# A change to a kernel

A Trainium2 kernel in raw Bass. Each change is traced through the code before it is run; then its result is given, and at the end why.

## The inputs

From the reference program:

~~~python
D_MODEL = 1024
BATCH = 1
SEQ = 256
DEPTH = 2
GRID_W = 64
CTX_LEN = 256
D_MIX = D_MODEL
GROUP_W = D_MIX // 4
GLA_HEADS = 4
GLA_DV = GROUP_W // GLA_HEADS
GLA_DK = GLA_DV // 2
GLA_QK_W = GLA_HEADS * GLA_DK
GLA_GATE_RANK = 16
GLA_GATE_NORM = 16.0
GLA_CHUNK = 64
CONF_WIDTH = 31
SC_WIDTH = 3
POOL_WINDOWS = (2, 4, 8, 16)
POOL_GROUPS = 4
POOL_GW = GROUP_W // POOL_GROUPS
N_GROUPS = 4
EXPERTS_PER_GROUP = 8
N_EXPERTS = N_GROUPS * EXPERTS_PER_GROUP
TOP_K_INNER = 2
D_EXPERT = D_MODEL // 2
MOE_BLOCK = 256
NORM_EPS = 1e-6
IN_SPLITS = (GLA_QK_W, GLA_QK_W, GROUP_W, GROUP_W, GLA_GATE_RANK, GLA_GATE_RANK,
             2 * GROUP_W, GROUP_W, GROUP_W, GROUP_W, GROUP_W)
N_IN = 2 * GLA_QK_W + 2 * GLA_GATE_RANK + 8 * GROUP_W
kernel_name = 'hybrid_parallel_group_flow_block'
_drawn_inputs = setup_inputs
def setup_inputs(seed: int = 0) -> dict:
    key = jax.random.key(seed)
    keys = iter(jax.random.split(key, 32))
    def rnd(shape, scale):
        return jax.random.normal(next(keys), shape, jnp.float32) * scale
    L, D = DEPTH, D_MODEL
    return {
        'x': rnd((BATCH, SEQ, D), 1.0),
        'c': rnd((BATCH, D), 1.0),
        'ctx': rnd((BATCH, CTX_LEN, D), 1.0),
        'c_ctx': rnd((D,), 1.0),
        'w_mod': rnd((L, D, 6 * D), 0.5 * D ** -0.5),
        'b_mod': rnd((L, 6 * D), 0.02),
        'g_norm1': 1.0 + rnd((L, D), 0.05),
        'g_norm2': 1.0 + rnd((L, D), 0.05),
        'w_in': rnd((L, D, N_IN), D ** -0.5),
        'gla_w_gate_f': rnd((L, GLA_GATE_RANK, GLA_QK_W), GLA_GATE_RANK ** -0.5),
        'gla_b_gate_f': rnd((L, GLA_QK_W), 0.1),
        'gla_w_gate_b': rnd((L, GLA_GATE_RANK, GLA_QK_W), GLA_GATE_RANK ** -0.5),
        'gla_b_gate_b': rnd((L, GLA_QK_W), 0.1),
        'gla_g_out': 1.0 + rnd((L, GROUP_W), 0.05),
        'conf_w_dw': rnd((L, CONF_WIDTH, GROUP_W), CONF_WIDTH ** -0.5),
        'conf_b_dw': rnd((L, GROUP_W), 0.02),
        'conf_ln_g': 1.0 + rnd((L, GROUP_W), 0.05),
        'conf_ln_b': rnd((L, GROUP_W), 0.02),
        'sc_w_dw': rnd((L, SC_WIDTH, GROUP_W), SC_WIDTH ** -0.5),
        'pool_w': rnd((L, POOL_GROUPS, POOL_GW, POOL_GW), POOL_GW ** -0.5),
        'pool_scale': 1.0 + rnd((L, GROUP_W), 0.1),
        'w_out': rnd((L, D_MIX, D), D_MIX ** -0.5),
        'router_w_group': rnd((L, D, N_GROUPS), D ** -0.5),
        'router_b_group': rnd((L, N_GROUPS), 0.01),
        'router_w_expert': rnd((L, D, N_EXPERTS), D ** -0.5),
        'router_b_expert': rnd((L, N_EXPERTS), 0.01),
        'expert_w_in': rnd((L, N_EXPERTS, D, 2 * D_EXPERT), D ** -0.5),
        'expert_w_out': rnd((L, N_EXPERTS, D_EXPERT, D), D_EXPERT ** -0.5),
        'g_final': 1.0 + rnd((D,), 0.05),
    }
def setup_inputs(seed=0):
    import zlib
    import numpy as np
    out = dict(_drawn_inputs(seed))
    spreads = {}
    factors = {'c_ctx': 2.983,
     'gla_w_gate_f': 2.752,
     'gla_b_gate_f': 5.475,
     'gla_w_gate_b': 3.403,
     'gla_b_gate_b': 8.0,
     'gla_g_out': 5.184,
     'conf_b_dw': 5.134,
     'conf_ln_g': 5.796,
     'conf_ln_b': 21.34,
     'router_b_group': 14.404,
     'router_b_expert': 21.91,
     'pool_scale': 3.177}
    for name, (base, spread) in spreads.items():
        noise = np.random.default_rng([zlib.crc32(name.encode()), seed]).standard_normal(out[name].shape)
        drawn = base * np.exp(spread * noise) if base else spread * noise
        out[name] = jnp.asarray(drawn.astype(out[name].dtype))
    for name, factor in factors.items():
        out[name] = (out[name] * factor).astype(out[name].dtype)
    return out
~~~

## The kernel

This version passes the check below. Parts that the changes do not touch are left out, as marked.

~~~python
import numpy as np
from contextlib import ExitStack
import concourse.bass as bass
from concourse import mybir
ALU = mybir.AluOpType
ACT = mybir.ActivationFunctionType
F32 = mybir.dt.float32
BF16 = mybir.dt.bfloat16
I32 = mybir.dt.int32
U32 = mybir.dt.uint32
AX_X = mybir.AxisListType.X
P = 128
D = 1024
KT = D // P
DEPTH = 2
SEQ = 256
CTX = 256
XT_TILES = SEQ // P
TILES = (SEQ + CTX) // P
# ... lines 20 to 36 left out
NE = NG * EPG
# ... lines 38 to 40 left out
BLK = 32
QTR = D // 4
MAX_BLOCKS = 64
# ... lines 44 to 50 left out
PADW = 8
PX = GRID_W + 2 * PADW
POOL_X = ROWS * PX
POOL_N = POOL_X + CTX + 2 * PADW
def layer_tiles(l):
    return XT_TILES if l == DEPTH - 1 else TILES
CONST_COLS = {}
def _const_layout():
    at = 0
# ... lines 60 to 66 stand in the diff
CONST_N = _const_layout()
INV = CONST_COLS["inv"][0]
def constants():
    c = np.zeros((P, CONST_N), np.float32)
    def put(name, v):
        a, n = CONST_COLS[name]
        c[:, a:a + n] = v
    j, i = np.arange(P)[:, None], np.arange(P)[None, :]
# ... lines 75 to 87 left out
    put("tok1", P * np.arange(TILES)[None, :] + j + 1)
    put("qrow", j // BLK - 4)
    put("rev4", NG - np.arange(NG)[None, :])
    put("rev32", NE - np.arange(NE)[None, :])
    thr = np.tile(BLK * np.arange(16.0), (P, 2, 1))
    thr[:, 0, 0] = -1.0
    thr[0:3, 1, 0] = -1.0
    put("thr", thr.reshape(P, 32))
    put("expert", j)
# ... lines 97 to 102 stand in the diff
        return np.clip(t + win // 2, 0, length) - np.clip(t - win // 2, 0, length)
    for g, win in enumerate(WINDOWS):
        parts = slice(64 * (g % 2), 64 * (g % 2) + 64)
        for r in range(ROWS):
            inv[parts, g // 2, r * PX + PADW:r * PX + PADW + GRID_W] = 1.0 / counts(GRID_W, win)
        inv[parts, g // 2, POOL_X + PADW:POOL_X + PADW + CTX] = 1.0 / counts(CTX, win)
    put("inv", inv.reshape(P, -1))
    return c
def gla_steps(l):
    nt = layer_tiles(l)
# ... lines 113 to 139 left out
    jobs = []
# ... lines 141 to 143 left out
        elif name in ("modT", "nextT"):
# ... lines 145 to 147 left out
        elif name in ("rms", "modu"):
# ... lines 149 to 154 left out
def psum_jobs(l, opened=False):
    nt = layer_tiles(l)
    jobs = []
# ... lines 158 to 179 left out
    jobs += [(("kv", t, par), "D") for t in (2, 3, 0, 1) for par in range(2)]
    jobs += scan_jobs(l, opened)
    more = l + 1 < DEPTH
# ... lines 183 to 189 stand in the diff
           ("lists",): 2,           ("tables",): 3}
class PsumJobs:
    def __init__(self, jobs):
        self.keys = [k for k, _ in jobs]
        self.readers = [c for _, c in jobs]
        self.at = {k: i for i, k in enumerate(self.keys)}
# ... lines 196 to 204 left out
        self.next = 0
# ... lines 206 to 235 left out
def build(nc, t_in, out):
    ctx = ExitStack()
    with ctx:
        def sb(name, shape, dt=F32):
            return ctx.enter_context(nc.sbuf_tensor(name, shape, dt))
        def sem(name):
            return ctx.enter_context(nc.semaphore(name))
        SLOT = 4 * D
        ring = sb("ring", [P, 6 * SLOT])
        X = sb("resid", [P, TILES, D])
        gates = sb("gates", [P, 2, D])
        actT = sb("actT", [P, KT * TILES * P])
        work = sb("work", [P, 6144])
        states = sb("states", [P, SLOT])
# ... lines 250 to 271 left out
        gtab = sb("gtab", [P, MAX_BLOCKS + 4], I32)
# ... lines 273 to 277 left out
        banks = ctx.enter_context(nc.psum_tensor("bank", [P, 8, 512], F32))
        PS = [banks[:, i, :] for i in range(8)]
        hd = nc.dram_tensor("h_rows", [4 * TILES * P, QTR], F32, kind="Internal").ap()
        gd = nc.dram_tensor("gate_rows", [2 * 2 * DEPTH, D], F32, kind="Internal").ap()
        def const(name, parts=P):
            a, n = CONST_COLS[name]
            return cst[0:parts, a:a + n]
# ... lines 285 to 287 left out
        def bc(ap, axis, n):
            v = ap.unsqueeze(axis)
            shape = list(v.shape)
            shape[axis] = n
            return v.broadcast_to(shape)
        ident = const("ident")
        ones = const("ones")
        slot = [ring[:, s * SLOT:(s + 1) * SLOT] for s in range(6)] + [states[:, :], work[:, 6144 - SLOT:], actT[:, :]]
# ... lines 296 to 307 left out
        scm = scp
        qbd = scb
        S = states[:, :].rearrange("p (i c n) -> p i c n", i=2, c=NCH)
# ... lines 311 to 319 stand in the diff
        raw = msb[:, 0:256]
        xeT = msb[:, 256:512].rearrange("p (i n) -> p i n", i=2)
        sil = msb[:, 512:640].rearrange("p (i n) -> p i n", i=2)
# ... lines 323 to 330 left out
        sm = Small()
        ss = sm(TILES)
        rstd = sm(TILES)
        sso = sm(TILES * HEADS)
        ro = sm(TILES * HEADS)
        warm = sm(1)
        dec = sm(2 * NCH).rearrange("p (i c) -> p i c", i=2)
        mt = sm(2 * KT).rearrange("p (v k) -> p v k", v=2)
# ... lines 339 to 345 stand in the diff
        place = sm(2 * TILES).rearrange("p (j t) -> p j t", j=2)
        l32 = [work[:, 2048 + 128 * i:2176 + 128 * i].rearrange("p (t n) -> p t n", t=TILES) for i in range(6)]
        nbrep = work[:, 2816:2944]
        at_place = gates[0:NE, 0, 0:PLACES]
        tabf = [work[:, 2944 + 64 * i:3008 + 64 * i] for i in range(2)]
        lgT = work[:, 3072:3584]
        mine = [lgT[:, 256 * j:256 * (j + 1)].rearrange("p (t s) -> p t s", t=TILES) for j in range(2)]
        first = work[:, 2048:2304].rearrange("p (t s) -> p t s", t=TILES)
        inblk = work[:, 3584:4096].rearrange("p (n b) -> p n b", b=MAX_BLOCKS)
        oneh = work[:, 4096:5120].rearrange("p (n s) -> p n s", s=P)
        rows2 = work[:, 5120:6144].rearrange("p (n w b) -> p n w b", w=2, b=MAX_BLOCKS)
        made, read_a, read_d = sem("made"), sem("read_a"), sem("read_d")
# ... lines 358 to 371 left out
        s_dve, s_act, s_pool = sem("vector_step"), sem("scalar_step"), sem("pool_step")
# ... lines 373 to 395 left out
        s_hd = sem("h_rows_stored")
# ... lines 397 to 402 left out
        s_tab = sem("gather_table_ready")
        s_iota = sem("iota_loaded")
        b_names = ("indices", "staged", "transposed", "tokens_ready", "hidden", "hidden_sb", "hidden_T", "silu",
# ... lines 406 to 411 stand in the diff
        s_mark = sem("pool_goes_on")
        s_paced = sem("stream_goes_on")
# ... lines 414 to 417 left out
        jobs = PsumJobs([j for l in range(DEPTH) for j in psum_jobs(l)])
        jobs.lay_out([k for l in range(DEPTH) for k, _ in psum_jobs(l, opened=True)])
# ... lines 420 to 428 left out
        def take(eng, l, *key):
            i = jobs.at[(l,) + key]
            eng.wait_ge(made, i + 1)
            return PS[jobs.where[(l,) + key]]
        def done(ins, who, l, *key):
            i = jobs.at[(l,) + key]
            jobs.taken[who].append(i)
            assert jobs.taken[who] == sorted(jobs.taken[who]) and jobs.upto[i][who] == len(jobs.taken[who]), key
            return ins.then_inc(read_a if who == "A" else read_d, 1)
        def got(eng, who, l, *key):
            eng.wait_ge(read_a if who == "A" else read_d, jobs.upto[jobs.at[(l,) + key]][who])
# ... lines 440 to 464 left out
        def state_in(d, c):
            n = ORDER[d].index(c)
# ... lines 467 to 472 stand in the diff
            logit = take(dve, l, "routerT")[:, 0:nt * (NE + NG)].rearrange("p (t n) -> p t n", t=nt)
            lg, le = logit[:, :, NE:], logit[:, :, 0:NE]
            gm, cm, dv, e2, den, pg, v1, v2 = [small_t(z) for z in rr]
            d4, e4, c4, o4 = [big_t(z) for z in r4]
            rev4, rev32 = bc(const("rev4"), 1, nt), bc(const("rev32"), 1, nt)
            link(red(gm, lg, ALU.max))
            ins = tt(d4, lg, bc(gm, 2, NG), ALU.subtract)
# ... lines 480 to 488 left out
            got(dve, "D", l, "routerT")
            for top, (v, oh) in enumerate(((v1, oh1), (v2, oh2))):
                link(red(v, lm, ALU.max))
                link(tt(t1, lm, bc(v, 2, NE), ALU.subtract))
                link(stt(t2, t1, 0.0, rev32, ALU.is_ge, ALU.mult))
                link(red(cm, t2, ALU.max))
                link(tt(oh, t2, bc(cm, 2, NE), ALU.is_equal))
                if top == 0:
                    link(stt(lm, oh, -4.0 * BIG, lm, ALU.mult, ALU.add))
# ... lines 498 to 504 stand in the diff
            ins = ts(cnt[0:NE, 0:16], thr, bank[0:NE, 0:1], None, ALU.is_lt)
            done(ins, "D", l, "cnt")
            got(dve, "D", l, "cnt")
            link(red(cnt[0:NE, 16:17], cnt[0:NE, 0:16], ALU.add))
            ts(nbrep[0:NE, :], const("ones", NE), cnt[0:NE, 16:17], None, ALU.mult).then_inc(s_nb, 1)
            bank = take(dve, l, "pos")
# ... lines 511 to 513 left out
            done(ins, "D", l, "pos")
            got(dve, "D", l, "pos")
            red(pos[:, 0, 0:nt], t1, ALU.add)
            link(red(pos[:, 1, 0:nt], t2, ALU.add))
            at, bk, sl = [z[:, :, 0:nt] for z in (pos, blk, place)]
            for j in range(2):
# ... lines 520 to 525 stand in the diff
                                bank[0:1, 0:2 * NE].rearrange("p (a e) -> p a e", a=2))
                done(dve.tensor_copy(xtab[0:1, 3 * PLACES:3 * PLACES + 1], bank[0:1, 2 * NE:2 * NE + 1]), "D", l, "blocks")
                got(dve, "D", l, "blocks")
                dve.sem_inc(s_xt, 1)
            else:
                done(dve.tensor_copy(ahead_of[0:NE, :], bank[0:NE, 0:2]), "D", l, "blocks")
                got(dve, "D", l, "blocks")
                ts(at_place, const("block", NE)[:, 0:PLACES], ahead_of[0:NE, 0:1], cnt[0:NE, 0:1], ALU.is_equal,
# ... lines 534 to 559 left out
            if not more:
                bank = take(dve, l, "lists")
                done(dve.tensor_copy(xrow[0:1, 0:3 * PLACES + 2], bank[0:1, 0:3 * PLACES + 2]), "D", l, "lists")
# ... lines 563 to 566 left out
                ts(empty, row(count_at), 0.0, None, ALU.is_equal)
                link(ts(row(turns), row(turns), 1.0 / 3, 1.0 / 3, ALU.mult, ALU.add))
                stt(pad, const("block", 1)[:, 0:PLACES], row(in_all), empty, ALU.add, ALU.mult)
                link(ts(row(turns), row(turns), 12582912.0, -12582912.0, ALU.add, ALU.add))
                tt(row(count_at), row(count_at), empty, ALU.add)
                link(ts(row(turns), row(turns), 2.0, None, ALU.max))
                tt(row(first_at), row(first_at), pad, ALU.add)
                link(stt(row(in_all), row(turns), 3.0, row(in_all), ALU.mult, ALU.add))
# ... lines 575 to 583 stand in the diff
            if l + 1 < DEPTH:
                for h in range(2):
                    quarter(l + 1, 2 + h, l, "nextT", 1, h)
        def blocks_before(eng, at):
            return eng.value_load(xtab[0:1, bass.ds(at, 1)], min_val=1, max_val=MAX_BLOCKS)
        def blocks_in_all(eng):
            return eng.value_load(xtab[0:1, 3 * PLACES:3 * PLACES + 1], min_val=6, max_val=MAX_BLOCKS)
        def blocks_of(eng, at):
            n = eng.value_load(xtab[0:1, bass.ds(at + PLACES, 1)], min_val=1, max_val=SEQ * 2 // BLK)
            first = eng.value_load(xtab[0:1, bass.ds(at, 1)], min_val=0, max_val=MAX_BLOCKS)
# ... lines 594 to 598 left out
        def load_modulation(eng, l):
            b = t_in["b_mod"][l].rearrange("(i p k) -> p i k", p=P, k=KT)
            eng.dma_start(bmod[:, :, :], b).then_inc(s_mpar[l], 16)
            eng.dma_start(gnorm[:, :], t_in["g_norm2"][l].rearrange("(p k) -> p k", k=KT)).then_inc(s_mpar[l], 16)
        def load_params(eng, l):
            n = 0
            def ld(o, i):
                nonlocal n
                eng.dma_start(o, i).then_inc(s_par[l], 16)
                n += 1
            row = lambda name: t_in[name][l:l + 1, :]
            ld(vecs[0:CONF_K, :], t_in["conf_w_dw"][l])
            ld(vecs[V_CB:V_CB + 1, :], row("conf_b_dw"))
            ld(vecs[V_LG:V_LG + 1, :], row("conf_ln_g"))
            ld(vecs[V_LB:V_LB + 1, :], row("conf_ln_b"))
            ld(vecs[V_SC:V_SC + SC_K, :], t_in["sc_w_dw"][l])
            ld(vecs[V_PS:V_PS + 1, :], row("pool_scale"))
            ld(wgate[0:RANK, 0:QK_W], t_in["gla_w_gate_f"][l])
            ld(wgate[RANK:2 * RANK, QK_W:2 * QK_W], t_in["gla_w_gate_b"][l])
            ld(wgate[2 * RANK:2 * RANK + 1, 0:QK_W], row("gla_b_gate_f"))
            ld(wgate[2 * RANK:2 * RANK + 1, QK_W:2 * QK_W], row("gla_b_gate_b"))
            ld(gout[:, :], row("gla_g_out").broadcast_to([P, GROUP_W]))
            for g in range(4):
                h = 64 * (g % 2)
                ld(poolw[h:h + 64, g // 2, h:h + 64], t_in["pool_w"][l, g])
            ld(wre[:, :, :], t_in["router_w_expert"][l].rearrange("(p k) n -> p k n", k=KT))
            ld(wrg[:, :, :], t_in["router_w_group"][l].rearrange("(p k) n -> p k n", k=KT))
            for g in (0, 64):
                ld(rbias[g:g + NE, :], t_in["router_b_expert"][l:l + 1, :].rearrange("o n -> n o"))
                ld(rbias[g + NE:g + NE + NG, :], t_in["router_b_group"][l:l + 1, :].rearrange("o n -> n o"))
            assert n == N_PAR, n
        xg_clear = []
        block = ctx.enter_context(nc.Block())
        @block.sync
        def _(sp):
            sp.dma_start(craw[:, 0, :], t_in["c"][0].rearrange("(p k) -> p k", k=KT)).then_inc(s_c, 16)
            sp.dma_start(craw[:, 1, :], t_in["c_ctx"].rearrange("(p k) -> p k", k=KT)).then_inc(s_c, 16)
            sp.dma_start(X[:, 0:XT_TILES, :], t_in["x"][0].rearrange("(t p) d -> p t d", p=P)).then_inc(s_in[0], 16)
            sp.dma_start(X[:, XT_TILES:, :], t_in["ctx"][0].rearrange("(t p) d -> p t d", p=P)).then_inc(s_in[1], 16)
            for l in range(DEPTH):
                for local, key in enumerate(stream(l)):
                    s, _ = chunks.where[key]
                    n = key[2]
                    if local >= (2 if l else 6):
                        sp.wait_ge(slot_ready[chunks.where[stream(l)[local - 2]][0]],
                                   chunks.where[stream(l)[local - 2]][1])
                    if local >= 4:
                        before = max(i for i in range(local) if stream_slots(l)[i] == s)
                        sp.wait_ge(made, jobs.at[last_use(stream(l)[before])] + 1)
                    elif l:
# ... lines 649 to 651 left out
                        if s == 2:
                            sp.wait_ge(b_out[l - 1], of_29 + 0)
                        else:
                            sp.wait_ge(b_hid[l - 1], (of_29 if s < 2 else of_30) + 0)
                        sp.sem_inc(s_paced, 1)
                    dst = slot_view(key)
                    if key[1] == "mod" and n < 4:
                        src = wmod[key[0]][:, :, 0:2 * D].rearrange("p k (i q c) -> p k i q c", i=2, q=4)[:, :, :, n, :]
                        dst = dst.rearrange("p k (i c) -> p k i c", i=2)
# ... lines 661 to 666 left out
                    if key == (0, "win", 0):
                        first_win = dst, src
                        dst, src = dst[:, 0:4, :], src[:, 0:4, :]
                    sp.dma_start(dst, src).then_inc(slot_ready[s], 16)
                    if key == (0, "mod", 1):
                        dst, src = first_win
                        sp.dma_start(dst[:, 4:, :], src[:, 4:, :]).then_inc(s_win0, 16)
                def expert_chunk(e, c, s):
                    if c == 2:
                        src = ewout[bass.ds(e + NE * l, 1), :, :, :].rearrange("o p k n -> (o p) k n")
                        dst = slot[s].rearrange("p (k n) -> p k n", k=4)
                    else:
                        src = ewin[bass.ds(e + NE * l, 1), c, :, :].rearrange("o p n -> (o p) n")
                        dst = slot[s]
                    sp.dma_start(dst, src).then_inc(slot_ready[s], 16)
# ... lines 682 to 688 stand in the diff
                    if s == 5 or key == (l, "wout", 0):
# ... lines 690 to 696 stand in the diff
                    elif s == 6:
# ... lines 698 to 705 stand in the diff
                    sp.dma_start(gfin, t_in["g_final"].rearrange("(o d) -> o d", o=1).broadcast_to([P, D])).then_inc(s_gf, 16)
                def refill(at, j):
                    gone = blocks_before(sp, at - 2)
                    e = at if l + 1 < DEPTH else expert_at(sp, at)
                    for c in range(3):
                        sp.wait_ge((b_scA, b_hid, b_out)[c][l], gone + 0)
                        sp.sem_inc(s_paced, 1)
                        expert_chunk(e, c, expert_slot(j, c))
                sp.wait_ge(s_xt, l + 1)
# ... lines 715 to 720 left out
            for t in range(XT_TILES):
                sp.wait_ge(s_fin, t + 1)
                sp.dma_start(out[0, t * P:(t + 1) * P, :], X[:, t, :]).then_inc(s_out, 16)
            sp.wait_ge(s_out, 16 * XT_TILES)
        @block.gpsimd
        def _(pool):
            steps = [0]
            def link(ins):
                steps[0] += 1
                ins.then_inc(s_pool, 1)
                pool.wait_ge(s_pool, steps[0])
# ... lines 732 to 735 left out
            for l in range(DEPTH):
# ... lines 737 to 744 left out
                def load_gates():
                    pool.wait_ge(s_gs, 16 * (2 * l + 1))
                    row = 4 * l
                    pool.dma_start(gates[:, 0:vs, :], bc(gd[row:row + vs, :], 0, P)).then_inc(s_gb, 16)
                def load_expert_gates():
                    pool.wait_ge(s_gs, 16 * (2 * l + 2))
                    row = 4 * l + 2
                    for g in range(4):
                        pool.dma_start(egate[BLK * g:BLK * (g + 1), 0:vs, :],
                                       bc(gd[row:row + vs, QTR * g:QTR * (g + 1)], 0, BLK)).then_inc(s_eg5, 16)
# ... lines 755 to 765 left out
                for m in range(2):
# ... lines 767 to 770 left out
                    inv = const("inv").rearrange("p (m n) -> p m n", m=2)[:, m, :]
# ... lines 772 to 785 left out
                    pool.sem_inc(s_pdiff, 1)
                for t in range(nt):
                    for d in range(2):
# ... lines 789 to 791 left out
                        pool.tensor_tensor(qbd[:, d, 0:2 * P].rearrange("p (h i) -> p h i", h=2),
                                           bc(qdT[:, d, t * P:(t + 1) * P], 1, 2), bc(const("pair"), 2, P),
# ... lines 794 to 798 left out
                    if t == nt - 1:
                        store_gates(5)
                        load_expert_gates()
# ... lines 802 to 807 stand in the diff
                pool.memset(ye[0], 0.0).then_inc(s_pool, 1)
                steps[0] += 1
                pool.memset(sel, 0.0).then_inc(b_sel[l], 1)
                pool.sem_inc(b_t1[l], 1)
                pool.wait_ge(s_res, sum(LAYER_T[:l + 1]))
                pool.wait_ge(s_pool, steps[0])
                rows_h = hd[0:4 * nt * P, :]
                def gather(b, k):
                    pool.tensor_copy(gidx[:, b:b + 1], gtab[:, bass.ds(k, 1)]).then_inc(b_idx[l], 1)
                    pool.wait_ge(b_idx[l], k - 1)
                    pool.sem_inc(s_mark, 1)
# ... lines 819 to 822 left out
                def stage(b, k):
                    pool.wait_ge(b_t1[l], k + 1)
                    pool.sem_inc(s_mark, 1)
                    pool.tensor_copy(xs, xg[:, b, :]).then_inc(b_xs[l], 1)
                    pool.wait_ge(b_xs[l], k + 1)
                    pool.sem_inc(s_mark, 1)
                for b in range(2):
# ... lines 830 to 837 stand in the diff
                for b in range(2):
                    gather(b, b + 2)
                pool.wait_ge(s_xt, l + 1)
# ... lines 841 to 844 left out
                        pool.wait_ge(b_gath[l][b], i * 16)
                        stage(b, i * 2 + b)
                        gather(b, i * 2 + b + 2)
# ... lines 848 to 857 stand in the diff
            def link(ins):
                steps[0] += 1
                ins.then_inc(s_act, 1)
                act.wait_ge(s_act, steps[0])
            def copy(o, i, func=ACT.Copy, **kw):
                return act.activation(o, i, func, **kw)
# ... lines 864 to 884 left out
            def root_of_squares(l, n, t):
                if n == 1:
                    act.wait_ge(s_res, sum(LAYER_T[:l]) + t + 1)
                elif l and t < LAYER_T[l - 1]:
                    act.wait_ge(s_comb, 2 * l - 1 + (t // 2 if LAYER_T[l - 1] == TILES else t))
                    act.wait_ge(s_gend, l)
                scratch = xn[:, t, :] if n else work[:, 4096 + 1024 * (t % 2):5120 + 1024 * (t % 2)]
                link(act.activation(scratch, X[:, t, :], ACT.Square, accum_out=ss[:, t:t + 1]))
                copy(rstd[:, t:t + 1], ss[:, t:t + 1], ACT.Sqrt, bias=const("eps"), scale=1.0 / D).then_inc(s_ss, 1)
            def norm(l, tiles):
                for t in range(tiles):
                    if l == 0 and t % XT_TILES == 0:
                        act.wait_ge(s_in[t // XT_TILES], 16)
                    root_of_squares(l, 0, t)
            def second_norm(l, t):
                root_of_squares(l, 1, t)
                act.wait_ge(s_rstd, norm_base(l, 1) + t + 1)
                act.activation(xn[:, t, :], X[:, t, :], ACT.Copy, scale=rstd[:, t:t + 1]).then_inc(s_xn, 1)
# ... lines 903 to 921 left out
            for l in range(DEPTH):
# ... lines 923 to 975 left out
                copy(flat, flat, ACT.Ln, bias=1.0).then_inc(s_lab, 1)
                got(act, "D", l, "mean")
                copy(sg[:, :, 0:N], glu[:, :, 0:N], ACT.Square).then_inc(s_sq, 1)
# ... lines 979 to 1015 left out
                def squares(t):
# ... lines 1017 to 1023 left out
                    copy(so, so, ACT.Sqrt, bias=const("eps"), scale=1.0 / DV).then_inc(s_ro, 1)
# ... lines 1025 to 1034 left out
                for g in range(2):
                    rows = slice(64 * g, 64 * g + NE + NG)
                    ins = copy(lgT[0:NE + NG, 0:N].rearrange("p (u g i) -> p g u i", g=2, i=P)[:, g, :, :],
                               bank[rows, 0:N // 2].rearrange("p (u i) -> p u i", i=P), ACT.Identity,
                               bias=rbias[rows, :])
                done(ins, "A", l, "router")
# ... lines 1041 to 1064 stand in the diff
                    gate_T = PS[2][:, 0:256].rearrange("p (i n) -> p i n", i=2)[:, :, 0:2 * BLK]
                    copy(sil, gate_T, ACT.Silu).then_inc(b_sil[l], 1)
                act.activation(warm, const("eps"), ACT.Sqrt)
            norm(DEPTH, XT_TILES)
        @block.tensor
        def _(pe):
            mm = pe.matmul
# ... lines 1072 to 1147 left out
            for l in range(DEPTH):
# ... lines 1149 to 1408 left out
                mm(bank[:, 0:nt * NE].rearrange("p (t e) -> p t e", t=nt), nbrep[0:NE, :],
                   bc(const("before32", NE), 1, nt), start=False, stop=True, skip_group_check=True).then_inc(made, 1)
                bank = open_(l, "blocks")
                if l + 1 < DEPTH:
                    mm(bank[0:1, 0:NE], nbrep[0:NE, 0:1], const("before", NE)[:, 0:NE], start=True, stop=True)
                    mm(bank[0:1, NE:2 * NE], nbrep[0:NE, 0:1], const("ident", NE)[:, 0:NE], start=True, stop=True)
                    ins = mm(bank[0:1, 2 * NE:2 * NE + 1], nbrep[0:NE, 0:1], const("ones", NE)[:, 0:1], start=True,
                             stop=True)
                else:
                    before = const("before", NE)[:, 0:NE]
                    mm(bank[0:NE, 0:1], before, cnt[0:NE, 0:1], start=True, stop=True)
                    ins = mm(bank[0:NE, 1:2], before, nbrep[0:NE, 0:1], start=True, stop=True)
                ins.then_inc(made, 1)
                if l + 1 < DEPTH:
# ... lines 1423 to 1429 stand in the diff
                            ins = mm(bank[BLK * g:BLK * (g + 1), 0:QTR], first[:, t, BLK * b:BLK * (b + 1)],
                                     htok[:, t, QTR * g:QTR * (g + 1)], start=t == 0, stop=t == nt - 1)
                    ins.then_inc(made, 1)
                if l + 1 < DEPTH:
                    mod_T(l, 1, "next")
                def tokens_T():
                    for i in range(2):
                        ins = tr(PS[0][:, i * P:(i + 1) * P], xs[:, i * P:(i + 1) * P], ident)
                    ins.then_inc(b_t1[l], 1)
# ... lines 1439 to 1441 left out
                pe.wait_ge(b_xs[l], 1)
                tokens_T()
                if l + 1 == DEPTH:
                    pe.wait_ge(s_onl, 1)
                    bank = open_(l, "lists")
                    for i, v in enumerate((ahead_of[0:NE, 1:2], nbrep[0:NE, 0:1], const("expert", NE))):
                        mm(bank[0:1, PLACES * i:PLACES * (i + 1)], v, at_place, start=True, stop=True)
                    mm(bank[0:1, 3 * PLACES:3 * PLACES + 1], nbrep[0:NE, 0:1], const("ones", NE)[:, 0:1], start=True,
                       stop=True)
                    mm(bank[0:1, 3 * PLACES + 1:3 * PLACES + 2], cnt[0:NE, 0:1], const("ones", NE)[:, 0:1], start=True,
                       stop=True).then_inc(made, 1)
                pe.wait_ge(s_oneh, l + 1)
                bank = open_(l, "tables")
                for i in range(2 * nt):
# ... lines 1456 to 1462 stand in the diff
                def hidden(h, s):
                    w = slot[s].rearrange("p (k n) -> p k n", k=4)
                    for k in range(4):
                        c = 4 * h + k
                        for g in range(4):
                            q = slice(BLK * g, BLK * (g + 1))
                            ins = mm(PS[1][q, 0:256], xeT[:, c % 2, BLK * (c // 2):BLK * (c // 2 + 1)],
# ... lines 1470 to 1491 left out
                whole = nt == XT_TILES
                if whole:
                    pe.wait_ge(b_ye[l], 1)
                    pe.wait_ge(b_sel[l], 1)
                    scatter(0, True)
                pe.wait_ge(s_xt, l + 1)
                def expert(e, j, landed):
                    s0, s1, s2 = [expert_slot(j, c) for c in range(3)]
                    n, first = blocks_of(pe, e)
                    with pe.Fori(0, n) as b:
                        k = first + b
# ... lines 1503 to 1505 left out
                        pe.wait_ge(b_ye[l], k + 1)
                        pe.wait_ge(b_sel[l], k + 1)
# ... lines 1508 to 1513 stand in the diff
                        tokens_T()
                        pe.wait_ge(b_raw[l], k + 1)
                        hidden_T()
                        if not whole:
# ... lines 1518 to 1531 left out
                pe.wait_ge(b_ye[l], count + 1)
                pe.wait_ge(b_sel[l], count + 1)
# ... lines 1534 to 1543 left out
        def _(dve):
# ... lines 1545 to 1549 left out
            def link(ins):
                dve.wait_ge(s_dve, step(ins))
            tt = dve.tensor_tensor
            ts = dve.tensor_scalar
            stt = dve.scalar_tensor_tensor
# ... lines 1555 to 1582 left out
                    done(dve.tensor_reduce(mt[:, :, 4 * h:4 * h + 4], rows, AX_X, ALU.add), "D", l, "modT", i, h)
# ... lines 1584 to 1651 left out
            for l in range(DEPTH):
# ... lines 1653 to 1661 left out
                for t in range(TILES):
                    invert_rms(l, 0, t)
                    dve.wait_ge(s_rstd, norm_base(l, 0) + t + 1)
                    ts(xn[:, t, :], X[:, t, :], rstd[:, t:t + 1], None, ALU.mult).then_inc(s_xn, 1)
# ... lines 1666 to 1695 left out
                dve.sem_inc(s_u, 1)
# ... lines 1697 to 1774 left out
                dve.sem_inc(s_S, 1)
# ... lines 1776 to 1805 left out
                def turned_next(i):
                    for h in range(2):
                        quarter(l + 1, 2 * i + h, l, "nextT", i, h)
                stages = {"o": rows, "out": residual, "modT": lambda i: shift_scale(l, i), "nextT": turned_next,
                          "rms": lambda t: invert_rms(l, 1, t), "modu": lambda half: modulate_half(l, half)}
                for name, *args in gla_steps(l):
                    if name in stages:
# ... lines 1813 to 1819 stand in the diff
                def turn(k):
                    if not whole:
                        dve.wait_ge(b_scA[l], k + 1)
# ... lines 1823 to 1825 left out
                    up = PS[2][:, 0:256].rearrange("p (i n) -> p i n", i=2)[:, :, 2 * BLK:]
                    tt(hT, sil, up, ALU.mult).then_inc(b_hT[l], 1)
                    dve.wait_ge((b_scA if whole else b_scB)[l], k + 1)
                    ts(sel[:, 0:N], iota[:, 0:N], tabt[:, bass.ds(k, 1)], tabw[:, bass.ds(k, 1)], ALU.is_equal,
                       ALU.mult).then_inc(b_sel[l], 1)
                    if not whole:
                        added(1, b_evB[l])
                    dve.wait_ge(b_out[l], k + 1)
# ... lines 1834 to 1839 stand in the diff
                dve.wait_ge(s_eg5, 16 * 4 * (l + 1))
                dve.sem_inc(b_evB[l], 1)
                count = blocks_in_all(dve)
# ... lines 1843 to 1845 left out
                if whole:
# ... lines 1847 to 1856 left out
            dve.wait_ge(s_rstd, norm_base(DEPTH, 0) + XT_TILES)
            dve.wait_ge(s_gf, 16)
            for t in range(XT_TILES):
                stt(X[:, t, :], X[:, t, :], rstd[:, t:t + 1], gfin, ALU.mult, ALU.mult).then_inc(s_fin, 1)
# ... lines 1861 to 1881 left out
~~~

## The check

Each version is built for the chip and then run in the instruction-level simulator with its race detector on. The run must end, and the outputs must be finite and agree with the reference within bounds. A version can fail by a data race, a semaphore race, a deadlock, NaN or inf, wrong values, a read of memory that it has not written, or a refusal by the build. The simulator fills memory that was never written with NaN and refuses most reads of bytes that still belong to an earlier tile. The race detector takes semaphore waits and drains, with what follows from them, as order. Queue order serves between TensorE's matmuls and transposes, except in the row-tile case below; on another engine it does not order a compute instruction's write after an earlier compute instruction's read, whatever the distance. It also counts as data races, when nothing orders them, two engines on one PSUM bank and 32-partition quadrant, reads included; two matmuls from different row tiles of one tiling mode into one bank and quadrant; and two Pool instructions in which different Q7 cores both read or both write the same 16 partitions, the cores being counted from each operand's start partition. A wait on an engine's compute instruction covers its earlier compute instructions. Most reads of SBUF or PSUM bytes last written under another tensor's name are refused, padding included.

## Change 1, to the kernel above

~~~diff
--- before.py
+++ after.py
@@ -60,7 +60,7 @@
     for name, n in (("ident", P), ("ones", P), ("before", P), ("cum_f", P), ("cum_b", P), ("after", P),
                     ("prev", P), ("sel", 2), ("heads", HEADS), ("pair", 2), ("eps", 1), ("chunks", 2),
                     ("tok1", TILES), ("qrow", 1), ("rev4", NG), ("rev32", NE), ("thr", 2 * 16), ("expert", 1),
-                    ("before32", NE), ("slot", P), ("block", MAX_BLOCKS), ("inv", 2 * POOL_N)):
+                    ("before32", NE), ("slot", P), ("block", MAX_BLOCKS), ("rows_ahead", MAX_BLOCKS), ("inv", 2 * POOL_N)):
         CONST_COLS[name] = (at, n)
         at += n
     return at
@@ -97,6 +97,7 @@
     put("before32", BLK * (j < np.arange(NE)[None, :]))
     put("slot", i % BLK)
     put("block", np.arange(MAX_BLOCKS)[None, :])
+    put("rows_ahead", BLK * np.arange(2, MAX_BLOCKS + 2)[None, :])
     inv = np.zeros((P, 2, POOL_N), np.float32)
     def counts(length, win):
         t = np.arange(length)
@@ -183,7 +184,7 @@
     jobs += [(("router",), "A")] * opened + [(("next", 2), "A")] * more + half_jobs(1) + [(("router",), "A")] * (not opened)
     jobs += [(("routerT",), "D")] + [(("htok", t, h), "A") for t in range(nt) for h in range(2)]
     jobs += [(("cnt",), "D"), (("pos",), "D"), (("blocks",), "D")]
-    jobs += [(("next", 3), "A")] * more + [(("first", 0), ""), (("first", 1), "")]
+    jobs += [(("next", 3), "A")] * more + [(("first", 0), "")] + [(("first", 1), "")] * more
     jobs += ([(k, "") for k, _ in turned_jobs("nextT", 1)] if more else [(("lists",), "D")]) + [(("tables",), "D")]
     return [((l,) + k, c) for k, c in jobs]
 BANK_OF = {("blocks",): 1, ("next", 3): 2, ("first", 0): 4, ("first", 1): 5, ("nextT", 1, 0): 6, ("nextT", 1, 1): 7,
@@ -311,9 +312,11 @@
         pin = states[:, 0:2 * POOL_N].rearrange("p (m n) -> p m n", m=2)
         pA = states[:, 2 * POOL_N:3 * POOL_N]
         pB = states[:, 3 * POOL_N:4 * POOL_N]
-        htok = states[:, 0:4096].rearrange("p (t d) -> p t d", t=TILES)
+        htoks = [states[:, 0:4096].rearrange("p (t d) -> p t d", t=TILES), X[:, XT_TILES:, :]]
         xg = work[:, 0:512].rearrange("p (b n) -> p b n", b=2)
         xs = work[:, 512:768]
+        picks = work[:, 0:BLK * XT_TILES].rearrange("p (t s) -> p t s", t=XT_TILES)
+        picked = work[:, 256:256 + 2 * BLK * XT_TILES].rearrange("p (j t s) -> p j t s", j=2, t=XT_TILES)
         iota = work[:, 768:1280]
         ye = [work[:, 1280:1536], msb[:, 768:1024]]
         sel = work[:, 1536:2048]
@@ -339,7 +342,7 @@
         r4 = [sm(TILES * NG).rearrange("p (t n) -> p t n", t=TILES) for _ in range(4)]
         rr = [sm(TILES) for _ in range(8)]
         wt = sm(2 * TILES).rearrange("p (j t) -> p j t", j=2)
-        pos = sm(2 * TILES).rearrange("p (j t) -> p j t", j=2)
+        pos_all = sm(2 * TILES)
         cnt = sm(17)
         ahead_of = sm(2)
         blk = sm(2 * TILES).rearrange("p (j t) -> p j t", j=2)
@@ -406,6 +409,7 @@
                    "act_ready", "out", "out_sb", "scatter_ready", "scattered", "scattered2", "added", "added2")
         b_idx, b_xs, b_t1, b_xeT, b_hid, b_raw, b_t2, b_sil, b_hT, b_out, b_ye, b_sel, b_scA, b_scB, b_evA, b_evB = [
             [sem(f"b_{n}{l}") for l in range(DEPTH)] for n in b_names]
+        b_pick, b_picks, b_g = [[sem(f"b_{n}{l}") for l in range(DEPTH)] for n in ("pick_terms", "picks", "rows_picked")]
         b_gath = [[sem(f"b_gathered{l}_{b}") for b in range(2)] for l in range(DEPTH)]
         s_xg = sem("s_first_blocks_on_chip")
         s_gend = sem("gathers_over")
@@ -467,6 +471,7 @@
             return S[:, d, ORDER[d][n - 1], :] if n else S0
         def route(dve, link, tt, ts, stt, quarter, first_tokens, l, nt):
             N = nt * P
+            pos = pos_all[:, 0:2 * nt].rearrange("p (j t) -> p j t", j=2)
             red = lambda o, i, op: dve.tensor_reduce(o, i, AX_X, op)
             small_t = lambda z: z[:, 0:nt]
             big_t = lambda z: z[:, 0:nt, :]
@@ -498,7 +503,8 @@
             tt(M, oh1, oh2, ALU.add).then_inc(s_M, 1)
             ins = tt(dv, v2, v1, ALU.subtract)
             ins.then_inc(s_ddh, 1)
-            dve.memset(gtab[:, MAX_BLOCKS:], 4000000)
+            if l + 1 < DEPTH:
+                dve.memset(gtab[:, MAX_BLOCKS:], 4000000)
             bank = take(dve, l, "cnt")
             more = l + 1 < DEPTH
             thr = const("thr", NE)[:, 0:16] if more else const("thr", NE)[:, 16:32]
@@ -520,6 +526,8 @@
                 ins = tt(mine[j][:, 0:nt, :], bc(const("block"), 1, nt), bc(pos[:, j, 0:nt], 2, MAX_BLOCKS), ALU.is_equal)
             link(ins)
             tt(first[:, 0:nt, :], mine[0][:, 0:nt, :], mine[1][:, 0:nt, :], ALU.add).then_inc(s_first, 1)
+            if not more:
+                tt(picks, mine[0][:, 0:nt, BLK:2 * BLK], mine[1][:, 0:nt, BLK:2 * BLK], ALU.add).then_inc(b_picks[l], 1)
             bank = take(dve, l, "blocks")
             if more:
                 dve.tensor_copy(xtab[0:1, 0:2 * PLACES].rearrange("p (a e) -> p a e", a=2)[:, :, 0:NE],
@@ -575,9 +583,10 @@
                 dve.tensor_copy(xtab[0:1, :], xrow[0:1, 0:3 * PLACES + 2]).then_inc(s_xt, 1)
             f0, f1 = tabf
             bank = take(dve, l, "tables")
-            link(ts(f1, bank[:, 0:MAX_BLOCKS], 0.0, 4.0e6, ALU.is_equal, ALU.mult))
-            link(stt(f0, bank[:, 0:MAX_BLOCKS], 4.0, f1, ALU.mult, ALU.add))
-            ts(gtab[:, 0:MAX_BLOCKS], f0, const("qrow"), None, ALU.add).then_inc(s_tab, 1)
+            if more:
+                link(ts(f1, bank[:, 0:MAX_BLOCKS], 0.0, 4.0e6, ALU.is_equal, ALU.mult))
+                link(stt(f0, bank[:, 0:MAX_BLOCKS], 4.0, f1, ALU.mult, ALU.add))
+                ts(gtab[:, 0:MAX_BLOCKS], f0, const("qrow"), None, ALU.add).then_inc(s_tab, 1)
             ts(tabt[:, :], bank[:, 0:MAX_BLOCKS], -1.0, None, ALU.add)
             ins = dve.tensor_copy(tabw[:, :], bank[:, MAX_BLOCKS:2 * MAX_BLOCKS])
             done(ins, "D", l, "tables")
@@ -682,7 +691,7 @@
                 if l + 1 < DEPTH:
                     ahead = (0, 1), (0, 0), (0, 2), (2, 1), (2, 0), (1, 0), (2, 2), (1, 1), (1, 2)
                 else:
-                    ahead = (0, 0), (2, 0), (0, 1), (0, 2), (2, 1), (2, 2), (1, 0), (1, 1), (1, 2)
+                    ahead = (0, 0), (2, 0), (0, 1), (1, 1), (0, 2), (2, 2), (2, 1), (1, 0), (1, 2)
                 for e, c in ahead:
                     s = expert_slot(e, c)
                     key = [k for k in stream(l) if chunks.where[k][0] == s][-1] if s < 4 else None
@@ -690,7 +699,7 @@
                         sp.wait_ge(s_pre, l + 1)
                     elif s < 4:
                         sp.wait_ge(made, jobs.at[last_use(key)] + 1)
-                    elif s == 4:
+                    elif s == 4 or s == 6 and l + 1 == DEPTH:
                         sp.wait_ge(made, jobs.at[(l, "o", LAYER_T[l] - 1)] + 1)
                     elif s == 8:
                         sp.wait_ge(made, jobs.at[(l, "htok", LAYER_T[l] - 1, 1)] + 1)
@@ -698,8 +707,7 @@
                         sp.wait_ge(s_hd, 16 * sum(LAYER_T[:l + 1]))
                         sp.wait_ge(made, jobs.at[(l, "first", 1)] + 1)
                     else:
-                        sp.wait_ge(made, jobs.at[(l, "tables")] + 1)
-                        sp.wait_ge(s_tab, l + 1)
+                        got(sp, "D", l, "tables")
                     expert_chunk(e, c, s)
                 if l + 1 == DEPTH:
                     got(sp, "D", l, "routerT")
@@ -802,6 +810,11 @@
                 pool.wait_ge(made, jobs.at[(l, "routerT")] + 1)
                 pool.iota(iota, pattern=[[1, 512]], base=0, channel_multiplier=0,
                           allow_small_or_imprecise_dtypes=True).then_inc(s_iota, 1)
+                if l + 1 == DEPTH:
+                    pool.memset(ye[0], 0.0).then_inc(b_ye[l], 1)
+                    pool.memset(sel, 0.0).then_inc(b_sel[l], 1)
+                    pool.sem_inc(s_gend, 1)
+                    continue
                 pool.memset(xg[:, :, :], 0.0).then_inc(s_pool, 1)
                 steps[0] += 1
                 xg_clear.append(steps[0])
@@ -830,8 +843,7 @@
                     pool.wait_ge(s_xg, 2 * l + b + 1)
                     stage(b, b)
                     if b == 0:
-                        if l + 1 < DEPTH:
-                            pool.wait_ge(made, jobs.at[(l, "nextT", 1, 1)] + 1)
+                        pool.wait_ge(made, jobs.at[(l, "nextT", 1, 1)] + 1)
                         pool.memset(ye[1], 0.0).then_inc(b_ye[l], 1)
                 pool.wait_ge(s_tab, l + 1)
                 pool.wait_ge(s_hd, 16 * sum(LAYER_T[:l + 1]))
@@ -848,10 +860,9 @@
                 for b in range(2):
                     pool.wait_ge(b_gath[l][b], turns * 16)
                 pool.sem_inc(s_gend, 1)
-                if l + 1 < DEPTH:
-                    got(pool, "D", l, "routerT")
-                    load_modulation(pool, l + 1)
-                    load_params(pool, l + 1)
+                got(pool, "D", l, "routerT")
+                load_modulation(pool, l + 1)
+                load_params(pool, l + 1)
         @block.scalar
         def _(act):
             steps = [0]
@@ -1041,24 +1052,32 @@
                 for t in range(nt):
                     for h in range(2):
                         bank = take(act, l, "htok", t, h)
-                        done(copy(htok[:, t, 512 * h:512 * (h + 1)], bank[:, :]), "A", l, "htok", t, h)
+                        done(copy(htoks[l][:, t, 512 * h:512 * (h + 1)], bank[:, :]), "A", l, "htok", t, h)
+                    if l + 1 == DEPTH:
+                        continue
                     got(act, "A", l, "htok", t, 1)
                     dst = hd[4 * P * t:4 * P * (t + 1), :].rearrange("(p h) n -> p (h n)", h=4)
-                    act.dma_start(dst, htok[:, t, :]).then_inc(s_hd, 16)
+                    act.dma_start(dst, htoks[l][:, t, :]).then_inc(s_hd, 16)
                 act.wait_ge(s_ddh, 2 * l + 1)
                 copy(r4[1][:, 0:nt, :], r4[0][:, 0:nt, :], ACT.Exp).then_inc(s_eg, 1)
                 act.wait_ge(s_ddh, 2 * l + 2)
                 copy(rr[3][:, 0:nt], rr[2][:, 0:nt], ACT.Exp).then_inc(s_eg, 1)
                 if l + 1 < DEPTH:
                     quarter_rows(l, 3, "next")
-                act.wait_ge(s_pool, xg_clear[l])
-                for b in range(2):
-                    bank = take(act, l, "first", b)
-                    copy(xg[:, b, :], bank[:, 0:QTR]).then_inc(s_xg, 1)
+                if l + 1 < DEPTH:
+                    act.wait_ge(s_pool, xg_clear[l])
+                    for b in range(2):
+                        bank = take(act, l, "first", b)
+                        copy(xg[:, b, :], bank[:, 0:QTR]).then_inc(s_xg, 1)
+                else:
+                    copy(xs, take(act, l, "first", 0)[:, 0:QTR]).then_inc(b_xs[l], 1)
                 act.wait_ge(s_xt, l + 1)
                 count = blocks_in_all(act)
                 act.activation(warm, const("eps"), ACT.Silu)
                 with act.Fori(0, count) as k:
+                    if l + 1 == DEPTH:
+                        act.wait_ge(b_g[l], k + 1)
+                        copy(xs, PS[3][:, QTR:2 * QTR]).then_inc(b_xs[l], 1)
                     act.wait_ge(b_hid[l], k + 1)
                     copy(raw, PS[1][:, 0:256]).then_inc(b_raw[l], 1)
                     act.wait_ge(b_t2[l], k + 1)
@@ -1423,7 +1442,8 @@
                     mod_product(l, 3, "next")
                 got(pe, "A", l, "htok", nt - 1, 1)
                 pe.wait_ge(s_first, l + 1)
-                for b in range(2):
+                htok = htoks[l]
+                for b in range(2 if l + 1 < DEPTH else 1):
                     bank = open_(l, "first", b)
                     for t in range(nt):
                         for g in range(4):
@@ -1456,7 +1476,8 @@
                     ins = mm(bank[:, 0:P], oneh[:, i, :], rows2[:, i, :, :].rearrange("p w b -> p (w b)"), start=i == 0,
                              stop=i == 2 * nt - 1)
                 ins.then_inc(made, 1)
-                pe.wait_ge(s_xg, 2 * l + 2)
+                if l + 1 < DEPTH:
+                    pe.wait_ge(s_xg, 2)
                 for c, s in (("A", read_a), ("D", read_d)):
                     pe.wait_ge(s, jobs.upto[jobs.next - 2][c])
                     freed[c] = jobs.upto[jobs.next - 2][c]
@@ -1508,6 +1529,15 @@
                         if not whole:
                             pe.wait_ge(b_evB[l], k + 1)
                         scatter(0, not whole).then_inc(b_scA[l], 1)
+                        if whole:
+                            got(pe, "D", l, "tables")
+                            pe.wait_ge(b_picks[l], k + 1)
+                            for t in range(nt):
+                                for g in range(4):
+                                    q = slice(BLK * g, BLK * (g + 1))
+                                    ins = mm(PS[3][q, QTR:2 * QTR], picks[:, t, :], htok[:, t, QTR * g:QTR * (g + 1)],
+                                             start=t == 0, stop=t == nt - 1)
+                            ins.then_inc(b_g[l], 1)
                         pe.wait_ge(slot_ready[s1], landed[1])
                         hidden(1, s1).then_inc(b_hid[l], 1)
                         pe.wait_ge(b_xs[l], k + 2)
@@ -1813,7 +1843,7 @@
                         stages[name](*args)
                 modulate_half(l, 1)
                 def tokens(k):
-                    dve.wait_ge(b_t1[l], k + 2)
+                    dve.wait_ge(b_t1[l], k + 2 if l + 1 < DEPTH else k + 1)
                     dve.tensor_copy(xeT, PS[0][:, 0:256].rearrange("p (i n) -> p i n", i=2)).then_inc(b_xeT[l], 1)
                 route(dve, link, tt, ts, stt, quarter, lambda: tokens(0), l, nt)
                 whole = nt == XT_TILES
@@ -1834,6 +1864,11 @@
                     for v in range(vs):
                         ins = tt(ye[v], PS[3][:, 0:QTR], egate[:, v, :], ALU.mult)
                     ins.then_inc(b_ye[l], 1)
+                    if whole:
+                        stt(picked.rearrange("p j t s -> p (j t) s"), bc(const("slot")[:, 0:BLK], 1, 2 * nt), const("rows_ahead")[:, bass.ds(k, 1)],
+                            bc(pos_all[:, 0:2 * nt], 2, BLK), ALU.add, ALU.is_equal).then_inc(b_pick[l], 1)
+                        dve.wait_ge(b_pick[l], k + 1)
+                        tt(picks, picked[:, 0, :, :], picked[:, 1, :, :], ALU.add).then_inc(b_picks[l], 1)
                 dve.wait_ge(s_xt, l + 1)
                 got(dve, "D", l, "tables")
                 dve.wait_ge(s_iota, l + 1)
~~~

### Trace

1. Hunks in order.
- Constants: `rows_ahead`, 64 columns before `inv`, value 32*(c+2) in column c.
- Jobs: `("first", 1)` only when `more`.
- Views: `htoks` (layer 0 `states`, layer 1 `X[:, 2:, :]`); `picks` = work[0:64], `picked` = work[256:384]; `pos_all`, re-viewed per layer.
- Semaphores: `b_pick`, `b_picks`, `b_g`, two each.
- Route: gtab work only in layer 0; `picks` first written in layer 1.
- SP: new `ahead` order in layer 1, slot 6 waits on "o", slot 7 on `got(sp, "D", l, "tables")`.
- Pool: layer 1 ends after memsets of `ye[0]` and `sel`; no gathers or staging.
- ACT: no `hd` store in layer 1; `xs` comes from PSUM.
- PE: one first block in layer 1, `s_xg` only in layer 0, matmuls into PS[3][:, 256:512] counted by `b_g`.
- DVE: `tokens` waits k+1 in layer 1; each turn makes the next `picks`.

2. Is the right block picked? Route writes mine[..., 32:64], slots 32 to 63, which is block 1. PE multiplies it in iteration k=0, for the tokens of k=1. Turn k computes `(slot + rows_ahead[k]) == pos`, with rows_ahead[0]=64, so block 2 is ready for iteration 1. Turn 5 gives 32*7=224, block 7, for iteration 6. The last turn makes block `count`, where no real position lies, so zeros go to an unused xs. The column index is below MAX_BLOCKS = 64. Appended empty blocks also match nothing and get zero rows.

3. Shapes. `pos_all[:, 0:4]` in layer 1 is (j t) with nt=2; route writes it through pos[:, 0, 0:2] and pos[:, 1, 0:2], so the flat four columns are exactly the written ones. With the old stride of TILES they would not be. In layer 0 all 8 are used. `slot` broadcast is [P,4,32], `pos_all` broadcast is [P,4,32], the scalar is [P,1], and the output is [P,4,32]. All are SBUF fp32 starting at partition 0. Whether an unseen line changes `pos` afterwards is left out; the printed ones take `at` from it for blk and place.

4. Counts on `b_picks`. Route gives 1, turn k gives k+2. PE waits k+1: 1 at k=0, 2 at k=1, n at k=n-1. Only DVE increments it. `b_pick` is 1 after turn 0, and DVE waits k+1, so the read of `picked` follows its write properly.

5. Can DVE overwrite `picks` under PE? Turn k writes after `dve.wait_ge(b_out[l], k + 1)`. The out matmuls of iteration k are issued after the picking matmuls, and a wait on PE covers those. Can DVE overwrite `picked` while its own earlier add reads it? Queue order does not serve there. The add of turn k increments `b_picks` to k+2; PE waits for that before the picking of k+1, and DVE waits for b_out k+2 before the next stt. The chain closes it.

6. `xs` and the token loop. ACT writes xs from first 0, b_xs=1. PE transposes it, b_t1=1, `tokens(0)` waits 1. In iteration k PE raises b_g to k+1; ACT waits for it and raises b_xs to k+2; PE waits k+2 and transposes, b_t1=k+2; `tokens(k+1)` waits k+2. Pool's extra b_t1 increment is skipped in layer 1 by `continue`, which matches the reduced wait; in layer 0 both stay. ACT's overwrite of xs follows b_g, whose matmuls come after the preceding transposes.

7. Does ACT wait on PE in a circle? ACT waits b_g, PE reaches it with b_ye, b_sel and b_picks of turn k-1. Those need b_out k, from iteration k-1. PE's `b_hid` increment comes after picking, and ACT copies xs before waiting on it. No circle.

8. Bank 3. "tables" has bank 3 and DVE reads it; `got(pe, "D", l, "tables")` precedes the first pick. Later, DVE reads PS[3][:, 0:256] in turn k-1 and raises b_ye to k+1, awaited by PE before picking in iteration k. ACT reads the upper half, and PE waits b_xs k+2 before going on to tokens and out. So DVE, ACT and PE do not meet in the bank. The picking `start` clears bits of a bank whose out group has closed; the Trainium skill's PSUM page says bits go, data stays. Four column quadrants with K=128 use no different row tiles.

9. Banks 4 and 5. Layer 1 scatter starts after `pe.wait_ge(b_xs[l], 1)`, and that increment is the ACT read of first 0. First 1 is not opened. Layer 0 still gets its two `s_xg` increments. `jobs.at[(l,"first",1)]` in SP is reached only for layer 0, because layer 1 slot 6 takes the branch above.

10. `htoks[1]` on the residual. Are X tiles 2 and 3 still needed? Layer 1's first norm reads all four tiles. ACT's squares are linked; DVE's xn writes signal `s_xn`, which leads through the projections to "htok". Layer 1's later residual, squares and output use tiles 0 and 1 only. PE waits `got(pe, "A", l, "htok", nt - 1, 1)`, then reads the bytes under the name resid. Nothing printed writes those tiles afterwards.

11. Slot 6 early in layer 1. It is `states`; its last occupant there is S, read by the "o" matmuls. The pool views precede S, and htok no longer goes there. SP waits for the made count of the last-tile "o". The order inside `gla_steps` is left out; slot 4 uses the same point as the end of the scan. The load cannot meet the token rows, which are now in X.

12. Slot 7 is work[2048:6144]. DVE's `tables` read signals after mine, the `picks` source and tabf; PE's table matmuls were made before it. `picks`, `picked`, `xs`, iota, ye[0] and sel end at 2048, so no weight DMA reaches them. The `ahead` reorder moves waits, none of which needs an expert load; landed counts are per slot.

13. Earlier use of work[0:768]. The old Pool clear of xg followed `made` routerT only. DVE writes `picks` after later made counts, ACT writes xs later still. Layer 0's gathers into xg end before `s_gend`, awaited in layer 1's norm.

14. Removed waits. `s_hd`, `s_tab`, `b_idx`, `b_gath` and `s_xg` of layer 1 have no printed waiter left. `s_gend` still reaches 2 for the final norm; Pool alone raises it. ye[0] now carries b_ye=1 and sel b_sel=1, which PE awaits before `scatter(0, True)`; with one variant in layer 1, ye[1] is not read there.

15. Space grows by 64 fp32 columns, 256 bytes, and six semaphores; neither total can be formed. A left-out use of the old name `htok` cannot be excluded, but all printed ones are changed.

16. No fault follows from the printed lines. The riskiest access is the picking write into bank 3 beside DVE's ye read; `pe.wait_ge(b_ye[l], k + 1)` closes it, with `b_xs` k+2 on the ACT side. The remaining doubt is in the early slot 6 load and unseen lines. The forecast is a pass.

Verdict before the run: it passes the check (chance of passing: 81 in 100).

### Result

The version passed the check. It also gave the right result on a Trainium2 chip.

## Why change 1 passed

A near version failed with a data race:

~~~text
PsumBankConflict: PSUM bank conflict (core 0): PE WRITE(bank) and the earlier DVE READ(bank) both use PSUM bank 3, partitions 0-31, and nothing orders them: the earlier instruction is DVE instruction #1188 and engine PE is only synchronized with DVE instructions through #1186.
Prior Instruction I-5330 : DVE TensorCopy out=[dt.float32@tabw_set:[[64, 128], [1, 64]]] in=[dt.float32@bank_set+1600:[[4096, 128], [1, 64]]]  update:S[read_d]++1
[cut]
~~~

From that version to this one:

~~~diff
--- before.py
+++ after.py
@@ -1531,4 +1531,5 @@
                         scatter(0, not whole).then_inc(b_scA[l], 1)
                         if whole:
+                            got(pe, "D", l, "tables")
                             pe.wait_ge(b_picks[l], k + 1)
                             for t in range(nt):
~~~

The new picking matmuls in layer 1 write `PS[3][q, QTR:2 * QTR]`. Bank 3 is also where `BANK_OF` puts `("tables",)`, and DVE reads that job twice: into `tabt`, then with `tensor_copy` into `tabw`, whose `done` increments `read_d`. In the first trip PE has no other printed wait that covers the second read. `b_ye` and `b_sel` start at 1 from Pool, and `b_picks` reaches 1 in `route`, before DVE reads the tables.

`got(pe, "D", l, "tables")`, placed before `pe.wait_ge(b_picks[l], k + 1)`, makes PE wait for that `read_d` increment. The check's bank and quadrant rule then has its order.

The near version differs by that line alone. Its message names the `tabw` copy from `bank_set+1600`, which is 3 * 512 + 64, the upper half of the tables result in bank 3, as DVE #1188, while PE was synchronized only through #1186. The PE writer's instruction is cut from the message; it is likely the first picking matmul.

Later trips hold by `pe.wait_ge(b_ye[l], k + 1)` against DVE and by `pe.wait_ge(b_xs[l], k + 2)` against ACT's read of the upper half. The PSUM page states the same bank and quadrant hazard for the chip.

The trace in hindsight. The forecast was right, and step 8 decided it: it named bank 3, the tables reader and the `got` that orders them. Step 16 ranked the `b_ye` read as the riskiest; the near run shows that the first-trip tables read is the one that fails when its wait is gone.

Step 2 is false in "The last turn makes block `count`": turn k makes block k+2, so turn count-1 makes block count+1, and the last trip picks block count, made one turn earlier. Both are empty, so nothing changes. Step 7 is loose in "Those need b_out k": in `turn` the `b_sel` increment comes before `dve.wait_ge(b_out[l], k + 1)` and follows the wait on `b_scA`, so only `b_ye` and `b_picks` need `b_out`. There is still no circle.

Steps 5, 10 and 11 rested on left-out lines: the place of the out matmuls, the projections, and the order in `gla_steps`. The pass settles for the simulator the doubts about the early slot 6 load, space and the name `htok`.

To carry over. When new matmuls go into a PSUM bank inside a loop, check the first trip separately: semaphores preset without waiting for the reads of the bank's previous job order nothing against them, so the last read of every engine that read that job must be ordered before the first trip's matmuls, as `got` does here.
